# A change to a kernel

A Trainium2 kernel in raw Bass. Each change is traced through the code before it is run; then its result is given, and at the end why.

## The inputs

From the reference program:

~~~python
D_MODEL = 1024
BATCH = 1
SEQ = 1024
DEPTH = 1
DEC_BATCH = 8
DEC_SEQ = 4
PAST_LEN = 8192
PAGE_SIZE = 128
HEAD_DIM = 64
D_A = D_MODEL // 2
N_HEADS_A = D_A // HEAD_DIM
DILATED_PATTERNS = ((128, 1), (512, 4), (2048, 16))
MAX_WINDOW = max(w for w, _ in DILATED_PATTERNS)
BAND_BLOCK = 128
POOL_WINDOWS = (2, 4, 8, 16)
N_POOL_GROUPS = len(POOL_WINDOWS)
D_B = D_MODEL // 4
POOL_GROUP_DIM = D_B // N_POOL_GROUPS
POOL_BUF = max(POOL_WINDOWS) - 1
D_C = D_MODEL // 4
N_HEADS_C = D_C // HEAD_DIM
N_MEM = 256
D_MIX = D_A + D_B + D_C
D_IN = 3 * D_A + D_B + D_C
SPLITS = (D_A, 2 * D_A, 3 * D_A, 3 * D_A + D_B)
N_EXPERT_GROUPS = 4
EXPERTS_PER_GROUP = 8
TOP_K_INNER = 2
D_EXPERT = D_MODEL // 4
DN_ALPHA = (2.0 * DEPTH) ** 0.25
DN_BETA = (8.0 * DEPTH) ** -0.25
LN_EPS = 1e-5
ATTN_SCALE = HEAD_DIM ** -0.5
kernel_name = "hymba_dilated_pool_hmoe_step"
~~~

The reference program's inputs, by name, type and shape:

~~~text
x_prompt: float32 [1, 1024, 1024]
x_sample: float32 [8, 4, 1024]
cache_win_k: float32 [1, 8, 2048, 8, 64]
cache_win_v: float32 [1, 8, 2048, 8, 64]
state_pool: float32 [1, 8, 15, 256]
cache_mem_k: float32 [1, 8, 256, 4, 64]
cache_mem_v: float32 [1, 8, 256, 4, 64]
mem_prompt: float32 [1, 256, 1024]
w_in: float32 [1, 1024, 2048]
w_mem_kv: float32 [1, 1024, 512]
w_pool: float32 [1, 4, 64, 64]
pool_scale: float32 [1, 256]
w_o: float32 [1, 1024, 1024]
ln1_g: float32 [1, 1024]
ln1_b: float32 [1, 1024]
ln2_g: float32 [1, 1024]
ln2_b: float32 [1, 1024]
w_r1: float32 [1, 1024, 4]
b_r1: float32 [1, 4]
w_r2: float32 [1, 4, 1024, 8]
b_r2: float32 [1, 4, 8]
w_gate: float32 [1, 4, 8, 1024, 256]
w_up: float32 [1, 4, 8, 1024, 256]
w_down: float32 [1, 4, 8, 256, 1024]
~~~

## The kernel

This version passes the check below. Parts that the changes do not touch are left out, as marked.

~~~python
from contextlib import ExitStack
import concourse.bass as bass
import numpy as np
from concourse import mybir
F32 = mybir.dt.float32
F32R = mybir.dt.float32r
U32 = mybir.dt.uint32
ALU = mybir.AluOpType
ACT = mybir.ActivationFunctionType
AX = mybir.AxisListType
P = 128
D = 1024
KT = D // P
SEQ = 1024
DB, DT = 8, 4
SMP = DB * DT
TOK = SEQ + SMP
CH = SEQ // P + 1
# ... lines 19 to 25 left out
NG, EPG = 4, 8
NE = NG * EPG
DE = 256
ALPHA = 2.0 ** 0.25
EPS = 1e-5
QS = -(HD ** -0.5)
MASKED = 1e30
# ... lines 33 to 40 left out
CAP = 112
# ... lines 42 to 49 left out
def shape_constants():
# ... lines 51 to 70 left out
    tri = (np.arange(P)[:, None] < np.arange(P)[None, :]).astype(np.float32)
    iota = np.broadcast_to(np.arange(P), (P, P))
# ... lines 73 to 79 left out
        self.eng, self.sem, self.n = eng, sem, 0
# ... lines 81 to 84 left out
def build(nc, I, O):
    ctx = ExitStack()
    with ctx:
        def sem(name):
            return ctx.enter_context(nc.semaphore(name))
        def overlay(name, off, a, b):
            with ExitStack() as place:
                if off:
                    place.enter_context(nc.sbuf_tensor(name + "_before", [P, off], F32))
# ... lines 94 to 107 left out
        PS = ctx.enter_context(nc.psum_tensor("psum", [P, 8 * 512], F32))
        CS = ctx.enter_context(nc.sbuf_tensor("consts", [P, 4 * P + 34 + 2 * CH], F32))
        ST = ctx.enter_context(nc.sbuf_tensor("stats", [P, 420], F32))
        h1_d = nc.dram_tensor("h1_d", [TOK, D], F32, kind="Internal").ap()
        pair_d = nc.dram_tensor("pair_d", [NPAIR, D], F32, kind="Internal").ap()
        def at(off, *dims):
            n = int(np.prod(dims))
            v, = (t[:, off - lo:off - lo + n] for lo, hi, t in arenas if lo <= off and off + n <= hi)
            if len(dims) == 2:
                v = v.rearrange("p (a b) -> p a b", a=dims[0])
            elif len(dims) == 3:
                v = v.rearrange("p (a b c) -> p a b c", a=dims[0], b=dims[1])
            elif len(dims) == 4:
                v = v.rearrange("p (a b c d) -> p a b c d", a=dims[0], b=dims[1], c=dims[2])
            return v
        def bank(n):
            return PS[:, 512 * n:512 * n + 512]
        ident, tri, ones, iota = (CS[:, P * n:P * n + P] for n in range(4))
        pool_inv = CS[:, 4 * P:4 * P + 34].rearrange("p (a b) -> p a b", a=2)
        tok1 = CS[:, 4 * P + 34:4 * P + 34 + CH]
        valid = CS[:, 4 * P + 34 + CH:4 * P + 34 + 2 * CH]
# ... lines 129 to 150 left out
        SA, SBF = at(27024 + 3584, 2, DB, PB + DT), at(31120 + 3584, 2, DB, PB + DT)
        WO = at(27024, KT, D)
# ... lines 153 to 162 stand in the diff
        SIL = [at(8192 + 256 * s, DE) for s in range(2)]
        ACTV = [at(8704 + 256 * s, DE) for s in range(2)]
        AT = [at(15872 + 256 * s, 2, P) for s in range(2)]
        YS = [at(9216 + D * s, D) for s in range(2)]
        OXGT, OSIL = at(20624, KT, P), at(8192, 2, P)
        GB2 = at(0, 2, D)
        YP = [at(off, 2, D) for off in (18576, 20624, 22672, 24720, 27024, 29072, 31120, 33168, 44688)]
        RF = [at(2048 + D * c, D) for c in range(CH)]
        SPARE = at(11264, D)
        MN, DEN, RD = ST[:, 0:96], ST[:, 96:192], ST[:, 192:288]
        SMN, SDEN, SRD = ST[:, 288:291], ST[:, 291:294], ST[:, 294:297]
        BN = ST[:, 300:300 + 24].rearrange("p (c s) -> p c s", c=2)
        MV = ST[:, 330:330 + 4 * CH].rearrange("p (c s) -> p c s", c=CH)
# ... lines 176 to 179 left out
        RT = ctx.enter_context(nc.sbuf_tensor("routing", [P, 72], F32))
        FLAG = at(35300, 1).bitcast(U32)
        CNT, NB = at(35301, NE), at(35333, NE)
        EB = at(35365, BLOCKS).bitcast(U32)
        OPOS, OVAL = at(15872 + 512, 2, CH), at(15872 + 530, 2, CH, 4)
# ... lines 185 to 200 left out
        s_T, s_Td, s_Ta, s_PV, s_OB = sem("s_T"), sem("s_Td"), sem("s_Ta"), sem("s_PV"), sem("s_OB")
# ... lines 202 to 214 stand in the diff
        s_past = sem("s_past")
        s_wh, s_wl = sem("s_wh"), sem("s_wl")
# ... lines 217 to 224 left out
        o_pos, o_eb, o_oh, o_ohx, o_idx = (sem(n) for n in ("o_pos", "o_eb", "o_oh", "o_ohx", "o_idx"))
# ... lines 226 to 231 left out
        def row_sum(c):
# ... lines 233 to 235 left out
            return PS[:, 1024 * (j % 4):1024 * (j % 4) + 1024]
        def summed(eng, c):
            if c % 4:
                eng.wait_ge(s_ysum, PE_SUM.index(c) + 1)
# ... lines 240 to 246 stand in the diff
        W_G = {"q": 0, "k": 1, "v": 2, "u": 3, "m": 4}
        W_SLOT = [0, 1, 0, 1, 0]
# ... lines 249 to 257 left out
        for dest, grp, scale in ((QT, "q", QS), (KTT, "k", 1.0)):
# ... lines 259 to 308 left out
        def wo_parts(k):
            return WO[:, k, :], WOH[:, k, :], WOL[:, k, :]
        def cat_parts(c):
            return tuple(t[:, :, c * P:c * P + rows(c)] for t in (CAT, CATH, CATL))
# ... lines 313 to 350 left out
        def ring_ready(eng, e):
            n = ring_no[e]
            eng.wait_ge(s_ring[n % 2], 16 * sum(ring_dmas(f) for f in ring_user[n % 2:n + 1:2]))
# ... lines 354 to 384 left out
            k = slice(4 * half, 4 * half + 4)
            sp.dma_start(GUF[e % 4][:, k, :], I["w_gu"][e][:, k, :]).then_inc(s_gf[e % 4][half], 16)
# ... lines 387 to 399 stand in the diff
            if n >= 4:
# ... lines 401 to 409 stand in the diff
            xv = I["xT"].rearrange("(k p) n -> p k n", p=P)
            wv = I["w_in"]
            for k in range(KT):
                sp.dma_start(XF[:, k, :], xv[:, k, :]).then_inc(s_xk[k], 16)
                sp.dma_start(WF[0][:, k, :], wv[0][:, k, :]).then_inc(s_xk[k], 16)
                if k == 1:
                    sp.dma_start(CS[:, :], I["c_small"]).then_inc(s_const, 16)
# ... lines 417 to 471 left out
            for v, n in (("ln1_g", 0), ("ln1_b", 1)):
                sp.dma_start(GB[:, n, :], I[v].unsqueeze(0).broadcast_to([P, D])).then_inc(s_gb, 16)
            sp.dma_start(WRT, I["w_r"].rearrange("(k p) e -> p k e", p=P)).then_inc(s_gb, 16)
            sp.dma_start(RT[:, 0:36], I["b_r"].unsqueeze(0).broadcast_to([P, 36])).then_inc(s_gb, 16)
            def store_h1(c):
                sp.wait_ge(s_h1, c + 1)
# ... lines 478 to 505 stand in the diff
                    load_gu(sp, e, half)
                if e >= 5:
                    sp.wait_ge(s_y, e - 4)
                    load_dn(sp, e)
# ... lines 510 to 521 left out
            for v, n in (("ln2_g", 0), ("ln2_b", 1)):
                sp.dma_start(GB2[:, n, :], I[v].unsqueeze(0).broadcast_to([P, D])).then_inc(s_gb2, 16)
# ... lines 524 to 527 left out
            for c in range(CH):
                sp.dma_start(YP[c][0:rows(c), :, :], pr[c * P:c * P + rows(c), :, :]).then_inc(s_yp[c], 16)
            for c in range(CH):
                sp.wait_ge(s_fo, c + 1)
                sp.dma_start(O["y"][c * P:c * P + rows(c), :], RF[c][0:rows(c), :]).then_inc(s_out, 16)
# ... lines 533 to 536 left out
        def _(pe):
            def mm(out, lhsT, rhs, start, stop):
                return nc.tensor.matmul(out, lhsT, rhs, start=start, stop=stop, skip_group_check=True)
# ... lines 540 to 609 left out
            def x_step(e, u):
# ... lines 611 to 619 left out
                elif e[0] == "pool":
                    pe.wait_ge(s_pool, e[1] // 2 + 1)
                    if e[1] < 4:
                        t, hf = e[1] // 2, e[1] % 2
# ... lines 624 to 644 left out
                elif e[0] == "st":
                    _, g, hf = e
# ... lines 647 to 689 left out
            for u in range(NU):
# ... lines 691 to 695 left out
                        values(n - 1)
                for e in extra[u]:
# ... lines 698 to 717 stand in the diff
                for hf in range(2):
                    if c >= 1:
                        pe.wait_ge(s_hte, 2 * (c - 1) + hf + 1)
                    for j in range(4):
                        k = 4 * hf + j
                        last = nc.tensor.transpose(bank(4 + hf)[:, j * P:j * P + m], H1[0:m, c, k * P:k * P + P], ident[0:m, 0:m])
                    last.then_inc(s_ht, 1)
            def router(c):
                m = rows(c)
                if c == 0:
# ... lines 728 to 753 stand in the diff
                    pe.wait_ge(s_xl, 2 * e)
                for hf in range(2):
                    for j in range(4):
                        k = 4 * hf + j
                        last = nc.tensor.transpose(bank(hf)[:, j * P:j * P + CAP], XG[e % 5][0:CAP, k * P:k * P + P], ident[0:CAP, 0:CAP])
# ... lines 759 to 780 left out
            def down(e):
                pe.wait_ge(s_at, e + 1)
                pe.wait_ge(s_wd[e % 5], 16 * (e // 5 + 1))
                for n in range(2):
                    if e:
                        pe.wait_ge(s_yd, 2 * (e - 1) + n + 1)
                    for f in range(2):
                        last = mm(bank(4 + n)[0:CAP, :], AT[e % 2][:, f, 0:CAP], WD[e % 5][:, f, 512 * n:512 * n + 512], f == 0, f == 1)
# ... lines 789 to 794 stand in the diff
                    gather_transposes(e + 1)
                if e:
# ... lines 797 to 799 left out
            with overflow(pe):
                pe.wait_ge(s_yd, 2 * NE)
# ... lines 802 to 808 stand in the diff
                            k = 4 * hf + j
                            last = nc.tensor.transpose(bank(hf)[:, j * P:j * P + P], XG[0][:, k * P:k * P + P], ident)
# ... lines 811 to 836 left out
        def _(act):
            for j in range(splits_of[1][-1] + 1):
                rounded_part(act, j)
            for n in range(1, NPROJ, 2):
                act.wait_ge(s_proj, n + 1)
                proj_out(n, lambda to, src: nc.scalar.activation(to, src, ACT.Copy, scale=proj[n][4])).then_inc(s_pe_a, 1)
# ... lines 843 to 859 left out
            def x_act(e):
                if e in (("ss", 3), ("ss", 7)):
                    g = e[1] // 4
                    act.wait_ge(s_smin, g + 1)
                    nc.scalar.activation(SS[:, g, 0:NK + SMP], SS[:, g, 0:NK + SMP], ACT.Exp, scale=-1.0,
                                         bias=SMN[:, g:g + 1], accum_out=SDEN[:, g:g + 1]).then_inc(s_sexp, 1)
                if e == ("ms",):
                    act.wait_ge(s_smin, 3)
                    nc.scalar.activation(PMS, bank(xbank[e])[:, 0:N_MEM], ACT.Exp, scale=-1.0,
                                         bias=SMN[:, 2:3], accum_out=SDEN[:, 2:3]).then_inc(s_sexp, 1)
            def o_out(u):
# ... lines 871 to 874 left out
                nc.scalar.copy(CAT[:, hp + (0 if kind == "w" else 6), i * P:i * P + P], bank(6 + u % 2)[:, 0:P]).then_inc(s_OB, 1)
            exps(0, 0)
            exps(0, 1)
            for u in range(NU):
# ... lines 879 to 892 left out
                for k in WO_SPLIT_AT.get(u, ()):
# ... lines 894 to 897 left out
                    nc.scalar.copy(high, full).then_inc(s_hi, 1)
            o_out(NU - 1)
            def cat_rounded(c):
                act.wait_ge(s_OB, NU)
                act.wait_ge(s_xe, len(xlist))
                full, high, _ = cat_parts(c)
                nc.scalar.copy(high, full).then_inc(s_hi, 1)
            cat_rounded(0)
            cat_rounded(1)
            def h1t_copy(c):
# ... lines 908 to 933 stand in the diff
                for q in range(4):
# ... lines 935 to 937 left out
                    nc.scalar.copy(GUH[e % 2][:, k, :], GUF[e % 4][:, k, :]).then_inc(s_wh, 1)
            def tokens_rounded(e):
                for hf in range(2):
                    act.wait_ge(s_tp, e * 2 + (hf + 1))
                    if e >= 2:
                        act.wait_ge(s_gu, 2 * (e - 1))
                    nc.scalar.copy(XGH[e % 2][:, 4 * hf:4 * hf + 4, :],
                                   bank(hf).rearrange("p (j n) -> p j n", j=4)[:, :, 0:CAP]).then_inc(s_xh, 1)
            def silu(e):
# ... lines 947 to 949 left out
                nc.scalar.activation(SIL[e % 2][0:CAP, :], bank(2 + e % 2)[0:CAP, 0:DE], ACT.Silu).then_inc(s_sil, 1)
            def active_out(e):
                act.wait_ge(s_tt, e + 1)
                if e >= 2:
# ... lines 954 to 961 stand in the diff
                    active_out(e - 1)
# ... lines 963 to 968 left out
            with overflow(act):
                with act.Fori(0, BLOCKS) as b:
                    for hf in range(2):
                        act.wait_ge(o_tp, b * 2 + (hf + 1))
                        nc.scalar.copy(OXGT[:, 4 * hf:4 * hf + 4, :], bank(hf).rearrange("p (j n) -> p j n", j=4)).then_inc(o_xgt, 1)
# ... lines 974 to 977 left out
            for c in range(CH):
                m = rows(c)
                r, mu, sq, std = row_sum(c)[0:m, :], MV2[0:m, c, 0:1], MV2[0:m, c, 1:2], MV2[0:m, c, 2:3]
# ... lines 981 to 983 left out
                nc.scalar.activation(SPARE[0:m, :], r, ACT.Identity, scale=-1.0 / D, accum_out=mu).then_inc(s_mean2, 1)
                act.wait_ge(s_mean2, c + 1)
                nc.scalar.activation(SPARE[0:m, :], r, ACT.Square, bias=mu, accum_out=sq).then_inc(s_sq2, 1)
                act.wait_ge(s_sq2, c + 1)
                nc.scalar.activation(std, sq, ACT.Sqrt, scale=ALPHA ** 2 / 4 / D, bias=EPSC[0:m, :]).then_inc(s_std2, 1)
        @block.vector
        def _(dve):
# ... lines 991 to 1066 left out
            def normalised(c):
                m = rows(c)
                r, out, mu, std = row_sum(c)[0:m, :], RF[c][0:m, :], MV2[0:m, c, 0:1], MV2[0:m, c, 2:3]
# ... lines 1070 to 1078 left out
            def x_out(e):
# ... lines 1080 to 1084 left out
                elif e[0] == "pool":
                    if e[1] < 4:
                        t, hf = e[1] // 2, e[1] % 2
# ... lines 1088 to 1105 left out
                elif e[0] == "st":
                    _, g, hf = e
# ... lines 1108 to 1151 left out
            for u in range(NU):
# ... lines 1153 to 1172 left out
                for k in WO_SPLIT_AT.get(u, ()):
                    full, high, low = wo_parts(k)
                    dve.wait_ge(s_hi, len(splits) + k + 1)
                    V_.tensor_tensor(low, full, high.bitcast(F32), ALU.subtract).then_inc(s_lo, 1)
            def cat_rest(c):
                full, high, low = cat_parts(c)
                dve.wait_ge(s_hi, len(splits) + KT + c + 1)
# ... lines 1180 to 1285 stand in the diff
                    k = slice(2 * q, 2 * q + 2)
                    V_.tensor_tensor(GUL[e % 4][:, k, :], GUF[e % 4][:, k, :], GUH[e % 2][:, k, :].bitcast(F32), ALU.subtract).then_inc(s_wl, 1)
            def tokens_rest(e):
                for hf in range(2):
                    dve.wait_ge(s_xh, e * 2 + (hf + 1))
                    V_.tensor_tensor(XGL[e % 2][:, 4 * hf:4 * hf + 4, :], bank(hf).rearrange("p (j n) -> p j n", j=4)[:, :, 0:CAP],
                                     XGH[e % 2][:, 4 * hf:4 * hf + 4, :].bitcast(F32), ALU.subtract).then_inc(s_xl, 1)
            def active(e):
# ... lines 1294 to 1296 left out
                V_.tensor_tensor(ACTV[e % 2][0:CAP, :], SIL[e % 2][0:CAP, :], bank(2 + e % 2)[0:CAP, DE:2 * DE], ALU.mult).then_inc(s_av, 1)
            def y_out(e):
                dve.wait_ge(s_y, e + 1)
                if e >= 2:
                    dve.wait_ge(s_ys[e % 2], 16 * (e // 2))
                for n in range(2):
# ... lines 1303 to 1311 stand in the diff
                    weights_rest(e + 1)
                active(e)
# ... lines 1314 to 1317 left out
            with overflow(dve):
# ... lines 1319 to 1321 left out
                def ostep(ins):
                    n_o[0] += 1
                    ins.then_inc(o_pos, 1)
                    dve.wait_ge(o_pos, n_o[0])
# ... lines 1326 to 1333 left out
                ostep(V_.tensor_tensor(OTMP, OPRE[1].unsqueeze(1).broadcast_to([P, BLOCKS, NE]),
                                       iota[:, 0:BLOCKS].unsqueeze(2).broadcast_to([P, BLOCKS, NE]), ALU.is_le))
                ostep(V_.tensor_reduce(RX[:, 0, 0:BLOCKS] if BLOCKS <= NE else RX.rearrange("p c e -> p (c e)")[:, 0:BLOCKS], OTMP, AX.X, ALU.add))
                ostep(V_.tensor_scalar(EB, RX.rearrange("p c e -> p (c e)")[:, 0:BLOCKS], float(NE - 1), None, ALU.min))
                dve.sem_inc(o_eb, 1)
                dve.sem_inc(o_free, 1)
                ostep(V_.tensor_tensor(OPRE[0], OPRE[1], NB, ALU.subtract))
# ... lines 1341 to 1350 stand in the diff
                    ostep(V_.tensor_tensor(OVAL[:, k, :, 2], (v1, v2)[k], valid, ALU.mult))
                    ostep(V_.memset(OVAL[:, k, :, 3], 0.0))
                per_block = 5
                with dve.Fori(0, BLOCKS) as b:
# ... lines 1355 to 1357 left out
                    dve.wait_ge(o_free, b + 1)
                    bstep(V_.tensor_scalar(OPOS, OPOS, float(CAP), None, ALU.subtract), 1)
# ... lines 1360 to 1366 stand in the diff
                    bstep(V_.scalar_tensor_tensor(OPRE[0][:, 0:2], OLF[:, 0:2], -1.0, OPRE[0][:, 0:2], ALU.add, ALU.add), 4)
                    bstep(V_.tensor_copy(OLI, OPRE[0][:, 0:2]), 5)
                    dve.sem_inc(o_idx, 1)
                    dve.wait_ge(o_sil, b + 1)
                    V_.tensor_tensor(AT[0].rearrange("p a n -> p (a n)"), OSIL.rearrange("p a n -> p (a n)"),
                                     bank(2)[:, 256:512], ALU.mult).then_inc(o_at, 1)
                    dve.wait_ge(o_y, b + 1)
                    for n in range(2):
                        h = slice(512 * n, 512 * n + 512)
                        V_.scalar_tensor_tensor(YS[0][:, h], bank(4 + n), OLF[:, 2:3], XG[0][:, h], ALU.mult, ALU.add).then_inc(o_yd, 1)
# ... lines 1377 to 1380 left out
            def own_sum(c):
                dve.wait_ge(s_yp[c], 16)
                y = YP[c][0:rows(c)]
                V_.tensor_tensor(y[:, 0, :], y[:, 0, :], y[:, 1, :], ALU.add).then_inc(s_vsum, 1)
# ... lines 1385 to 1390 left out
        def _(pool):
# ... lines 1392 to 1415 left out
            pool.sem_inc(s_sum, 1)
            sums(US, SA, SBF, PB + DT, sample_ap)
            pool.sem_inc(s_sum, 1)
            pool.wait_ge(s_mix, CH)
# ... lines 1420 to 1423 left out
            pool.wait_ge(s_idx, 1)
            pool.wait_ge(s_h1d, 16 * CH)
            def await_(sem_, count):
                pool.wait_ge(sem_, count)
                pool.sem_inc(s_past, 1)
# ... lines 1429 to 1435 left out
            await_(s_idx, 1)
# ... lines 1437 to 1441 left out
            await_(s_zero, 2)
            gather(2)
# ... lines 1444 to 1449 stand in the diff
            await_(s_yd, 2 * NE)
            scatter(NE - 1)
            with overflow(pool):
                with pool.Fori(0, BLOCKS) as b:
                    await_(o_idx, b + 1)
                    G.indirect_dma_start(XG[0], None, h1_d, bass.IndirectOffsetOnAxis(ap=OLI[:, 0:1], axis=0),
                                         bounds_check=last_token, oob_is_err=False).then_inc(o_g, 16)
                    await_(o_yd, b * 2 + 2)
# ... lines 1458 to 1460 left out
                    pool.sem_inc(o_free, 1)
# ... lines 1462 to 1494 left out
def kernel(**inputs):
# ... lines 1496 to 1499 left out
    ins = {n: nc.dram_tensor(n, a.shape, F32, kind="ExternalInput").ap() for n, a in arrays.items()}
# ... lines 1501 to 1504 left out
~~~

## The check

Each version is built for the chip and then run in the instruction-level simulator with its race detector on. The run must end, and the outputs must be finite and agree with the reference within bounds. A version can fail by a data race, a semaphore race, a deadlock, NaN or inf, wrong values, a read of memory that it has not written, or a refusal by the build. The simulator fills memory that was never written with NaN and refuses most reads of bytes that still belong to an earlier tile. The race detector takes semaphore waits and drains, with what follows from them, as order. Queue order serves between TensorE's matmuls and transposes, except in the row-tile case below; on another engine it does not order a compute instruction's write after an earlier compute instruction's read, whatever the distance. It also counts as data races, when nothing orders them, two engines on one PSUM bank and 32-partition quadrant, reads included; two matmuls from different row tiles of one tiling mode into one bank and quadrant; and two Pool instructions in which different Q7 cores both read or both write the same 16 partitions, the cores being counted from each operand's start partition. A wait on an engine's compute instruction covers its earlier compute instructions. Most reads of SBUF or PSUM bytes last written under another tensor's name are refused, padding included.

## Change 1, to the kernel above

~~~diff
--- before.py
+++ after.py
@@ -153,10 +153,8 @@
         H1 = at(35472, CH, D)
         GB = at(44688, 2, D)
         XR = [at(46736 + D * s, D) for s in range(2)]
-        RB = [at(48784 + D * s, D) for s in range(2)]
-        H1T = [at(50832, KT, P), at(16896, KT, P)]
-        WRT = at(17920, KT, 36)
-        LG = at(13600, CH, 36)
+        H1T = at(50832, KT, P)
+        WRT = at(16896, KT, 36)
         GUF = [at(x, KT, 2 * DE) for x in GU_AT]
         WD = [at(x, 2, D) for x in (11264, 44688, 46736, 48784, 41616)]
         XG = [at(x, D) for x in (31120, 32144, 50832, 35472, 36496)]
@@ -202,13 +200,14 @@
         s_xp, s_xe, s_sexp, s_smin, s_srd = sem("s_xp"), sem("s_xe"), sem("s_sexp"), sem("s_smin"), sem("s_srd")
         s_dve, s_pl = sem("s_dve"), sem("s_pl")
         s_wo = [sem(f"s_wo{i}") for i in range(2)]
-        s_gb, s_mix, s_r = sem("s_gb"), sem("s_mix"), sem("s_r")
+        s_gb, s_mix, s_r, s_mv, s_t = (sem(n) for n in ("s_gb", "s_mix", "s_r", "s_mv", "s_t"))
         s_x = [sem(f"s_x{i}") for i in range(2)]
-        s_std, s_nrm, s_z, s_h1 = sem("s_std"), sem("s_nrm"), sem("s_z"), sem("s_h1")
+        s_std, s_h1 = sem("s_std"), sem("s_h1")
         s_ht, s_hte, s_rt = sem("s_ht"), sem("s_hte"), sem("s_rt")
         s_h1d = sem("s_h1d")
         s_M, s_rank, s_oh, s_ohx, s_idx = sem("s_M"), sem("s_rank"), sem("s_oh"), sem("s_ohx"), sem("s_idx")
         s_rx, s_ra = sem("s_rx"), sem("s_ra")
+        s_pair, s_flag, s_gv, s_gs = (sem(n) for n in ("s_pair", "s_flag", "s_gv", "s_gs"))
         s_gf = [[sem(f"s_gf{i}_{h}") for h in range(2)] for i in range(4)]
         s_wd = [sem(f"s_wd{i}") for i in range(5)]
         s_gx = [sem(f"s_gx{i}") for i in range(5)]
@@ -240,7 +239,7 @@
             else:
                 eng.wait_ge(s_vsum, c // 4 + 1)
         def overflow(eng):
-            eng.wait_ge(s_idx, 1)
+            eng.wait_ge(s_flag, 1)
             return eng.If(eng.value_load(FLAG[0:1, 0:1], min_val=0, max_val=1) > 0)
         def rows(c):
             return P if c < CH - 1 else SMP
@@ -387,13 +386,18 @@
         def load_dn(sp, e):
             sp.dma_start(WD[e % 5], I["w_down"][e]).then_inc(s_wd[e % 5], 16)
         R0 = 13600 + 324
-        RM, RMP = at(R0, CH, NE), at(R0 + 288, CH, NE)
-        RE = [at(R0 + 576, CH, NE), at(R0 + 864, CH, NE)]
-        RL = at(R0 + 1152, CH, NE)
-        RANK = at(17800, CH, NE)
+        RE = [at(17920 + CH * NE * k, CH, NE) for k in range(2)]
+        RVT = [at(17184 + CH * NE * k, CH, NE) for k in range(2)]
+        RVG = [at(R0 + 576 + CH * NE * k, CH, NE) for k in range(2)]
         RX = at(R0 + 1440, CH, NE)
-        RV = at(9216, 2, CH, 96)
-        OH = [at(50832 + P * s, P) for s in range(4)]
+        RM, RMP = ([ST[:, NE * n:NE * n + NE] for n in r] for r in (range(0, 2), range(2, 5)))
+        LX, RL, RS, DOWN = (ST[:, NE * n:NE * n + NE] for n in range(5, 9))
+        ONCE = at(51856, P)
+        L1 = ONCE[:, 0:CH * NG].rearrange("p (c g) -> p c g", c=CH)
+        m1, p1, v1, v2, r1, r2, W2 = (ONCE[:, CH * n:CH * n + CH] for n in range(4, 11))
+        TOPG = ONCE[:, 100:104]
+        OH = [at(48784 + P * n, P) for n in range(16)] + [at(8192 + P * n, P) for n in range(2)]
+        OOH = [at(50832 + P * s, P) for s in range(4)]
         IDX = at(34960, 3 * NE).bitcast(U32)
         IDF = at(35056, 3 * NE)
         def transposed_out(eng, copy, n):
@@ -401,9 +405,6 @@
                 eng.wait_ge(s_PV, n - 3)
             w = 2 * P * len(items[n][1])
             return copy(PTB[n % 4].rearrange("p a b -> p (a b)")[:, 0:w], bank(4 + n % 2)[:, 0:w])
-        G1W = at(35152, 12 * CH)
-        RX1 = at(35260, CH * 4)
-        W2 = G1W[:, 0:CH]
         GS = IDF[:, 2 * NE:3 * NE]
         @block.sync
         def _(sp):
@@ -478,28 +479,29 @@
                 sp.dma_start(h1_d[c * P:c * P + rows(c), :], H1[0:rows(c), c, :]).then_inc(s_h1d, 16)
             for c in range(CH):
                 if c >= 2:
-                    sp.wait_ge(s_r, c - 1)
+                    sp.wait_ge(s_t, c - 1)
                 sp.dma_start(XR[c % 2][0:rows(c), :], I["x"][c * P:c * P + rows(c), :]).then_inc(s_x[c % 2], 16)
                 if COPIES_PROJ + COPIES_RING + c < len(copies):
                     copy_cache(COPIES_PROJ + COPIES_RING + c)
-                if c >= 3:
-                    store_h1(c - 3)
+                if c >= 2:
+                    store_h1(c - 2)
             sp.wait_ge(s_mix, CH)
             for half in range(2):
                 load_gu(sp, 0, half)
+            for c in range(CH - 2, CH):
+                store_h1(c)
             load_dn(sp, 0)
-            for c in range(CH - 3, CH):
-                store_h1(c)
             for e in (1, 2):
                 for half in range(2):
                     load_gu(sp, e, half)
                 load_dn(sp, e)
-            load_dn(sp, 3)
             sp.wait_ge(s_ht, 2 * CH)
             sp.wait_ge(s_h1d, 16 * CH)
             for half in range(2):
                 load_gu(sp, 3, half)
             load_dn(sp, 4)
+            sp.wait_ge(s_gs, 1)
+            load_dn(sp, 3)
             for e in range(4, NE):
                 for half in range(2):
                     sp.wait_ge(s_gu, 2 * (e - 4) + half + 1)
@@ -698,20 +700,20 @@
                     x_step(e, u)
             values(NI - 1)
             pe.wait_ge(s_OB, NU)
-            def mix(c):
-                if c >= 2:
+            def mix(c, n):
+                if n == 0 and c >= 2:
                     pe.wait_ge(s_r, c - 1)
                 m = rows(c)
                 pe.wait_ge(s_lo, len(splits) + KT + c + 1)
-                for n in range(2):
-                    o = PS[0:m, 1024 * (c % 2) + 512 * n:1024 * (c % 2) + 512 * n + 512]
-                    for k in range(KT):
-                        cat_h, cat_l = (t[:, k, :] for t in cat_parts(c)[1:])
-                        wo_h, wo_l = (t[:, 512 * n:512 * n + 512] for t in wo_parts(k)[1:])
-                        mm(o, cat_h, wo_h, k == 0, False)
-                        mm(o, cat_h, wo_l, False, False)
-                        last = mm(o, cat_l, wo_h, False, k == KT - 1)
-                last.then_inc(s_mix, 1)
+                o = PS[0:m, 1024 * (c % 2) + 512 * n:1024 * (c % 2) + 512 * n + 512]
+                for k in range(KT):
+                    cat_h, cat_l = (t[:, k, :] for t in cat_parts(c)[1:])
+                    wo_h, wo_l = (t[:, 512 * n:512 * n + 512] for t in wo_parts(k)[1:])
+                    mm(o, cat_h, wo_h, k == 0, False)
+                    mm(o, cat_h, wo_l, False, False)
+                    last = mm(o, cat_l, wo_h, False, k == KT - 1)
+                if n:
+                    last.then_inc(s_mix, 1)
             def h1_transposes(c):
                 pe.wait_ge(s_h1, c + 1)
                 m = rows(c)
@@ -728,26 +730,50 @@
                     pe.wait_ge(s_gb, 64)
                 pe.wait_ge(s_hte, 2 * c + 2)
                 for k in range(KT):
-                    last = mm(bank(6)[0:m, 36 * c:36 * c + 36], H1T[c % 2][:, k, 0:m], WRT[:, k, :], k == 0, k == KT - 1)
+                    last = mm(bank(6)[0:m, 36 * c:36 * c + 36], H1T[:, k, 0:m], WRT[:, k, :], k == 0, k == KT - 1)
                 last.then_inc(s_rt, 1)
+            def rank(c):
+                pe.wait_ge(s_M, c + 1)
+                m = rows(c)
+                o = bank(7)[0:m, NE * c:NE * c + NE]
+                mm(o, tri[0:m, 0:m], RM[c % 2][0:m, :], True, False)
+                mm(o, ones[:, 0:m], RMP[c % 3], False, True).then_inc(s_rank, 1)
+            def positions(c):
+                m = rows(c)
+                pe.wait_ge(s_oh, 2 * c + 1)
+                mm(bank(2)[:, 0:NE], OH[2 * c][0:m, :], RVT[0][0:m, c, :], c == 0, c == CH - 1)
+                pe.wait_ge(s_oh, 2 * c + 2)
+                mm(bank(2)[:, 0:2 * NE].rearrange("p (a e) -> p a e", a=2), OH[2 * c + 1][0:m, :],
+                   RVT[1][0:m, c, :].unsqueeze(1).broadcast_to([m, 2, NE]), False, c == CH - 1).then_inc(s_ohx, 1)
             for c in range(CH):
-                mix(c)
-                if c >= 1:
+                mix(c, 0)
+                if c:
                     h1_transposes(c - 1)
+                mix(c, 1)
+                if c:
+                    router(c - 1)
                 if c >= 2:
-                    router(c - 2)
+                    rank(c - 2)
+            for c in range(CH - 3):
+                positions(c)
             h1_transposes(CH - 1)
-            router(CH - 2)
             router(CH - 1)
-            pe.wait_ge(s_M, 1)
-            mm(bank(0)[:, 0:CH * NE], tri, RM.rearrange("p c e -> p (c e)"), True, False)
-            mm(bank(0)[:, 0:CH * NE], ones, RMP.rearrange("p c e -> p (c e)"), False, True)
-            mm(bank(0)[:, CH * NE:CH * NE + NE], ones, CNT, True, True).then_inc(s_rank, 1)
-            for n in range(2 * CH):
-                c, k = n // 2, n % 2
-                pe.wait_ge(s_oh, n + 1)
-                last = mm(bank(1)[:, 0:3 * NE], OH[n % 4], RV[:, k, c, :], n == 0, n == 2 * CH - 1)
-                last.then_inc(s_ohx, 1)
+            rank(CH - 2)
+            positions(CH - 3)
+            rank(CH - 1)
+            counts = bank(7)[:, CH * NE:CH * NE + NE]
+            mm(counts, ones, RMP[(CH - 1) % 3], True, False)
+            mm(counts, ones[0:SMP, :], RM[(CH - 1) % 2][0:SMP, :], False, True)
+            positions(CH - 2)
+            positions(CH - 1)
+            def gates():
+                pe.wait_ge(s_gv, 1)
+                for c in range(CH):
+                    m = rows(c)
+                    for k in range(2):
+                        last = mm(bank(7)[:, 320:320 + NE], OH[2 * c + k][0:m, :], RVG[k][0:m, c, :],
+                                  c == 0 and k == 0, c == CH - 1 and k == 1)
+                last.then_inc(s_gs, 1)
             def gather_transposes(e):
                 pe.wait_ge(s_gx[e % 5], 16 * (e // 5 + 1))
                 if e:
@@ -789,6 +815,7 @@
                 last.then_inc(s_y, 1)
             pe.wait_ge(s_idx, 1)
             gather_transposes(0)
+            gates()
             for e in range(NE):
                 gate_up(e)
                 if e + 1 < NE:
@@ -802,7 +829,7 @@
                 with pe.Fori(0, BLOCKS) as b:
                     for n in range(2 * CH):
                         pe.wait_ge(o_oh, b * 2 * CH + (n + 1))
-                        mm(bank(1)[:, 0:4], OH[n % 4], OVAL[:, n % 2, n // 2, :], n == 0, n == 2 * CH - 1).then_inc(o_ohx, 1)
+                        mm(bank(1)[:, 0:4], OOH[n % 4], OVAL[:, n % 2, n // 2, :], n == 0, n == 2 * CH - 1).then_inc(o_ohx, 1)
                     pe.wait_ge(o_g, b * 16 + 16)
                     for hf in range(2):
                         for j in range(4):
@@ -908,26 +935,19 @@
                 m = rows(c)
                 for hf in range(2):
                     act.wait_ge(s_ht, 2 * c + hf + 1)
-                    if c >= 2:
-                        act.wait_ge(s_rt, c - 1)
-                    nc.scalar.copy(H1T[c % 2][:, 4 * hf:4 * hf + 4, 0:m],
+                    if c >= 1:
+                        act.wait_ge(s_rt, c)
+                    nc.scalar.copy(H1T[:, 4 * hf:4 * hf + 4, 0:m],
                                    bank(4 + hf).rearrange("p (j n) -> p j n", j=4)[:, :, 0:m]).then_inc(s_hte, 1)
             for c in range(CH):
                 m = rows(c)
-                act.wait_ge(s_r, c + 1)
+                if c >= 1:
+                    h1t_copy(c - 1)
+                act.wait_ge(s_mv, c + 1)
                 nc.scalar.activation(MV[0:m, c, 2:3], MV[0:m, c, 1:2], ACT.Sqrt, bias=EPSC[0:m, :]).then_inc(s_std, 1)
-                act.wait_ge(s_nrm, c + 1)
-                nc.scalar.activation(H1[0:m, c, :], RB[c % 2][0:m, :], ACT.Identity, scale=MV[0:m, c, 2:3],
-                                     bias=MV[0:m, c, 3:4]).then_inc(s_z, 1)
                 if c + 2 < CH:
                     cat_rounded(c + 2)
-                if c >= 1:
-                    h1t_copy(c - 1)
             h1t_copy(CH - 1)
-            act.wait_ge(s_rx, 1)
-            nc.scalar.activation(RX1, RX1, ACT.Exp).then_inc(s_ra, 1)
-            act.wait_ge(s_rx, 2)
-            nc.scalar.activation(W2, W2, ACT.Exp).then_inc(s_ra, 1)
             def weights_rounded(e):
                 if e >= 2:
                     act.wait_ge(s_gu, 2 * (e - 1))
@@ -954,8 +974,11 @@
                     act.wait_ge(s_y, e - 1)
                 nc.scalar.copy(AT[e % 2][:, :, 0:CAP], bank(6)[:, 0:2 * P].rearrange("p (a n) -> p a n", a=2)[:, :, 0:CAP]).then_inc(s_at, 1)
             weights_rounded(0)
+            act.wait_ge(s_rx, 1)
+            nc.scalar.activation(L1, L1, ACT.Exp).then_inc(s_ra, 1)
+            act.wait_ge(s_rx, 2)
+            nc.scalar.activation(W2, W2, ACT.Exp).then_inc(s_ra, 1)
             weights_rounded(1)
-            act.wait_ge(s_idx, 1)
             tokens_rounded(0)
             for e in range(NE):
                 if e:
@@ -1180,106 +1203,109 @@
                 V_.tensor_tensor(low, full, high.bitcast(F32), ALU.subtract).then_inc(s_lo, 1)
             cat_rest(0)
             cat_rest(1)
-            def affine(c):
-                h = H1[0:rows(c), c, :]
-                dve.wait_ge(s_z, c + 1)
+            def first_norm(c):
+                m = rows(c)
+                x, h = XR[c % 2][0:m, :], H1[0:m, c, :]
+                mu, std = MV[0:m, c, 0:1], MV[0:m, c, 2:3]
+                dve.wait_ge(s_mix, c + 1)
+                dve.wait_ge(s_x[c % 2], 16 * (c // 2 + 1))
+                V_.scalar_tensor_tensor(x, x, ALPHA, PS[0:m, 1024 * (c % 2):1024 * (c % 2) + 1024], ALU.mult, ALU.add).then_inc(s_r, 1)
+                dve.wait_ge(s_r, c + 1)
+                for hf in range(2):
+                    last = V_.bn_stats(BN[0:m, 0, 6 * hf:6 * hf + 6], x[:, 512 * hf:512 * hf + 512])
+                step(last)
+                V_.bn_aggr(MV[0:m, c, 0:2], BN[0:m, 0, :]).then_inc(s_mv, 1)
+                dve.wait_ge(s_mv, c + 1)
                 if c == 0:
                     dve.wait_ge(s_gb, 64)
-                step(V_.tensor_tensor(h, h, GB[0:rows(c), 0, :], ALU.mult))
-                V_.tensor_tensor(h, h, GB[0:rows(c), 1, :], ALU.add).then_inc(s_h1, 1)
+                V_.scalar_tensor_tensor(h, x, mu, GB[0:m, 0, :], ALU.subtract, ALU.mult).then_inc(s_t, 1)
+                dve.wait_ge(s_std, c + 1)
+                step(V_.reciprocal(std, std))
+                dve.wait_ge(s_t, c + 1)
+                V_.scalar_tensor_tensor(h, h, std, GB[0:m, 1, :], ALU.mult, ALU.add).then_inc(s_h1, 1)
+            def chosen(c):
+                m = rows(c)
+                dve.wait_ge(s_rt, c + 1)
+                lg = bank(6)[0:m, 36 * c:36 * c + 36]
+                top, p, a, b = (x[0:m, c:c + 1] for x in (m1, p1, v1, v2))
+                lx, rl, rs, down_, g4 = (x[0:m, :] for x in (LX, RL, RS, DOWN, TOPG))
+                first, second = (RE[k][0:m, c, :] for k in range(2))
+                step(V_.tensor_tensor_reduce(L1[0:m, c, :], lg[:, 0:NG], RT[0:m, 0:NG], 1.0, -3e38, ALU.add, ALU.max, top))
+                step(V_.tensor_tensor(lx, lg[:, NG:36], RT[0:m, NG:36], ALU.add))
+                step(V_.scalar_tensor_tensor(g4, L1[0:m, c, :], top, down_[:, 0:NG], ALU.is_equal, ALU.mult))
+                step(V_.tensor_reduce(p, g4, AX.X, ALU.max))
+                step(V_.tensor_scalar(g4, g4, p, -MASKED, ALU.is_lt, ALU.mult))
+                step(V_.tensor_tensor(rl.rearrange("p (g e) -> p g e", g=NG), lx.rearrange("p (g e) -> p g e", g=NG),
+                                      g4.unsqueeze(2).broadcast_to([m, NG, EPG]), ALU.add))
+                step(V_.tensor_reduce(a, rl, AX.X, ALU.max))
+                step(V_.scalar_tensor_tensor(rs, rl, a, down_, ALU.is_equal, ALU.mult))
+                step(V_.tensor_reduce(p, rs, AX.X, ALU.max))
+                step(V_.tensor_scalar(first, rs, p, None, ALU.is_equal))
+                step(V_.scalar_tensor_tensor(rl, first, -2.0 * MASKED, rl, ALU.mult, ALU.add))
+                step(V_.tensor_reduce(b, rl, AX.X, ALU.max))
+                step(V_.scalar_tensor_tensor(rs, rl, b, down_, ALU.is_equal, ALU.mult))
+                step(V_.tensor_reduce(p, rs, AX.X, ALU.max))
+                step(V_.tensor_scalar(second, rs, p, None, ALU.is_equal))
+                V_.tensor_tensor(RM[c % 2][0:m, :], first, second, ALU.add).then_inc(s_M, 1)
+                if c + 1 < CH:
+                    dve.wait_ge(s_M, c + 1)
+                    step(V_.tensor_tensor(RMP[(c + 1) % 3], RMP[c % 3], RM[c % 2], ALU.add))
+                for k in range(2):
+                    V_.tensor_scalar(RVT[k][0:m, c, :], RE[k][0:m, c, :], tok1[0:m, c:c + 1], None, ALU.mult)
+            def placed(c):
+                m = rows(c)
+                dve.wait_ge(s_rank, c + 1)
+                for k in range(2):
+                    step(V_.tensor_tensor_reduce((LX, RS)[k][0:m, :], RE[k][0:m, c, :], bank(7)[0:m, NE * c:NE * c + NE], 1.0, 0.0,
+                                                 ALU.mult, ALU.add, (r1, r2)[k][0:m, c:c + 1]))
+                for k in range(2):
+                    V_.tensor_scalar(OH[2 * c + k][0:m, :], iota[0:m, :], (r1, r2)[k][0:m, c:c + 1], None, ALU.is_equal).then_inc(s_oh, 1)
+            step(V_.memset(ONCE, 0.0))
+            step(V_.memset(at(17920, 2 * CH * NE), 0.0))
+            step(V_.memset(RMP[0], 0.0))
+            step(V_.tensor_scalar(DOWN, iota[:, 0:NE], -1.0, float(NE), ALU.mult, ALU.add))
             for c in range(CH):
-                m = rows(c)
-                dve.wait_ge(s_mix, c + 1)
-                dve.wait_ge(s_x[c % 2], 16 * (c // 2 + 1))
-                if c >= 2:
-                    dve.wait_ge(s_z, c - 1)
-                step(V_.scalar_tensor_tensor(RB[c % 2][0:m, :], XR[c % 2][0:m, :], ALPHA,
-                                             PS[0:m, 1024 * (c % 2):1024 * (c % 2) + 1024], ALU.mult, ALU.add))
-                for hf in range(2):
-                    last = V_.bn_stats(BN[0:m, 0, 6 * hf:6 * hf + 6], RB[c % 2][0:m, 512 * hf:512 * hf + 512])
-                step(last)
-                V_.bn_aggr(MV[0:m, c, 0:2], BN[0:m, 0, :]).then_inc(s_r, 1)
-                dve.wait_ge(s_std, c + 1)
-                step(V_.reciprocal(MV[0:m, c, 2:3], MV[0:m, c, 2:3]))
-                V_.scalar_tensor_tensor(MV[0:m, c, 3:4], MV[0:m, c, 0:1], -1.0, MV[0:m, c, 2:3], ALU.mult, ALU.mult).then_inc(s_nrm, 1)
-                affine(c)
+                first_norm(c)
                 if c + 2 < CH:
                     cat_rest(c + 2)
-            step(V_.memset(LG, 0.0))
-            dve.wait_ge(s_rt, CH)
-            step(V_.tensor_copy(LG[:, 0:8, :].rearrange("p c e -> p (c e)"), bank(6)[:, 0:288]))
-            step(V_.tensor_copy(LG[0:SMP, 8, :], bank(6)[0:SMP, 288:324]))
-            dve.wait_ge(s_gb, 64)
-            step(V_.tensor_tensor(LG, LG, RT[:, 0:36].unsqueeze(1).broadcast_to([P, CH, 36]), ALU.add))
-            L1 = LG[:, :, 0:NG]
-            rx1 = RX1.rearrange("p (c e) -> p c e", c=CH)
-            m1, p1, v1, v2, r1, r2 = (G1W[:, CH * n:CH * n + CH] for n in range(1, 7))
-            g4 = [at(R0 + 1728, CH, 4), at(R0 + 1764, CH, 4)]
+                if c >= 1:
+                    chosen(c - 1)
+                if c >= 2:
+                    placed(c - 2)
+            chosen(CH - 1)
+            placed(CH - 2)
+            placed(CH - 1)
             def wide(x, n):
                 return x.unsqueeze(2).broadcast_to([P, CH, n])
-            def first_max(out, vals, top, n, scratch):
-                down_ = CS[:, 3 * P:3 * P + n].unsqueeze(1).broadcast_to([P, CH, n])
-                step(V_.tensor_reduce(top, vals, AX.X, ALU.max))
-                step(V_.tensor_tensor(scratch, vals, wide(top, n), ALU.is_equal))
-                step(V_.tensor_scalar(out, scratch, -1000.0, 1000.0, ALU.mult, ALU.add))
-                step(V_.tensor_tensor(out, out, down_, ALU.add))
-                step(V_.tensor_reduce(p1, out, AX.X, ALU.min))
-                step(V_.tensor_tensor(out, out, wide(p1, n), ALU.is_equal))
-            first_max(g4[0], L1, m1, NG, g4[1])
-            step(V_.tensor_tensor(rx1, L1, wide(m1, NG), ALU.subtract))
+            dve.wait_ge(s_ohx, CH)
+            empty, pair = RS, RL
+            step(V_.tensor_scalar(empty, bank(2)[:, 0:NE], 0.0, 1e6, ALU.is_equal, ALU.mult))
+            V_.scalar_tensor_tensor(IDX[:, 0:NE], bank(2)[:, 0:NE], -1.0, empty, ALU.add, ALU.add).then_inc(s_idx, 1)
+            step(V_.tensor_tensor(L1, L1, wide(m1, NG), ALU.subtract))
             dve.sem_inc(s_rx, 1)
-            step(V_.tensor_scalar(g4[0], g4[0], 1.0, MASKED, ALU.subtract, ALU.mult))
-            step(V_.tensor_tensor(RL.rearrange("p c (g e) -> p c g e", g=NG), LG[:, :, NG:36].rearrange("p c (g e) -> p c g e", g=NG),
-                                  g4[0].unsqueeze(3).broadcast_to([P, CH, NG, EPG]), ALU.add))
-            first_max(RE[0], RL, v1, NE, RX)
-            step(V_.tensor_scalar(RX, RE[0], -2.0 * MASKED, None, ALU.mult))
-            step(V_.tensor_tensor(RL, RL, RX, ALU.add))
-            first_max(RE[1], RL, v2, NE, RX)
-            for k in range(2):
-                step(V_.tensor_tensor(RE[k], RE[k], wide(valid, NE), ALU.mult))
-            step(V_.tensor_tensor(RM, RE[0], RE[1], ALU.add))
-            step(V_.memset(RMP[:, 0, :], 0.0))
-            for c in range(1, CH):
-                step(V_.tensor_tensor(RMP[:, c, :], RMP[:, c - 1, :], RM[:, c - 1, :], ALU.add))
-            step(V_.tensor_tensor(CNT, RMP[:, CH - 1, :], RM[:, CH - 1, :], ALU.add))
-            dve.sem_inc(s_M, 1)
             step(V_.tensor_tensor(W2, v2, v1, ALU.subtract))
             dve.sem_inc(s_rx, 1)
-            dve.wait_ge(s_ra, 1)
-            step(V_.tensor_reduce(p1, rx1, AX.X, ALU.add))
-            step(V_.reciprocal(p1, p1))
-            dve.wait_ge(s_ra, 2)
-            step(V_.tensor_scalar(v1, W2, 1.0, None, ALU.add))
-            step(V_.reciprocal(v1, v1))
-            step(V_.scalar_tensor_tensor(v1, v1, 2.0 / ALPHA, p1, ALU.mult, ALU.mult))
-            step(V_.tensor_tensor(v2, v1, W2, ALU.mult))
-            for k in range(2):
-                step(V_.tensor_tensor(RV[:, k, :, 0:NE], RE[k], wide(tok1, NE), ALU.mult))
-                step(V_.scalar_tensor_tensor(RV[:, k, :, NE:2 * NE], RE[k], float(k * TOK), RV[:, k, :, 0:NE], ALU.mult, ALU.add))
-                step(V_.tensor_tensor(RV[:, k, :, 2 * NE:3 * NE], RE[k], wide((v1, v2)[k], NE), ALU.mult))
-            dve.wait_ge(s_rank, 1)
-            for k in range(2):
-                step(V_.tensor_tensor(RX, RE[k], bank(0)[:, 0:CH * NE].rearrange("p (c e) -> p c e", c=CH), ALU.mult))
-                step(V_.tensor_reduce((r1, r2)[k], RX, AX.X, ALU.add))
-            if CAP < P:
-                for x in (r1, r2):
-                    step(V_.tensor_scalar(m1, x, float(CAP), 1e6, ALU.is_ge, ALU.mult))
-                    step(V_.tensor_tensor(x, x, m1, ALU.add))
-            for n in range(2 * CH):
-                c, k = n // 2, n % 2
-                if n >= 4:
-                    dve.wait_ge(s_ohx, n - 3)
-                V_.tensor_scalar(OH[n % 4], iota, (r1, r2)[k][:, c:c + 1], None, ALU.is_equal).then_inc(s_oh, 1)
-            step(V_.tensor_copy(RANK.rearrange("p c e -> p (c e)"), bank(0)[:, 0:CH * NE]))
-            step(V_.tensor_copy(CNT, bank(0)[:, CH * NE:CH * NE + NE]))
-            step(V_.tensor_reduce(NB[:, 0:1], CNT, AX.X, ALU.max))
-            step(V_.tensor_scalar(FLAG, NB[:, 0:1], float(CAP), None, ALU.is_gt))
-            dve.wait_ge(s_ohx, 2 * CH)
-            step(V_.tensor_copy(IDF[:, :], bank(1)[:, 0:3 * NE]))
-            step(V_.tensor_scalar(RX[:, 0:2, :].rearrange("p a b -> p (a b)"), IDF[:, 0:2 * NE], 0.0, 1e6, ALU.is_equal, ALU.mult))
-            step(V_.scalar_tensor_tensor(IDF[:, 0:2 * NE], IDF[:, 0:2 * NE], -1.0, RX[:, 0:2, :].rearrange("p a b -> p (a b)"), ALU.add, ALU.add))
-            step(V_.tensor_copy(IDX[:, 0:2 * NE], IDF[:, 0:2 * NE]))
-            dve.sem_inc(s_idx, 1)
+            step(V_.tensor_scalar(pair, bank(2)[:, NE:2 * NE], 0.0, float(TOK), ALU.is_gt, ALU.mult))
+            step(V_.scalar_tensor_tensor(pair, bank(2)[:, 0:NE], -1.0, pair, ALU.add, ALU.add))
+            V_.tensor_tensor(IDX[:, NE:2 * NE], pair, empty, ALU.add).then_inc(s_pair, 1)
+            def gate_values():
+                dve.wait_ge(s_ra, 1)
+                step(V_.tensor_reduce(p1, L1, AX.X, ALU.add))
+                step(V_.reciprocal(p1, p1))
+                dve.wait_ge(s_ra, 2)
+                step(V_.tensor_scalar(v1, W2, 1.0, None, ALU.add))
+                step(V_.reciprocal(v1, v1))
+                step(V_.scalar_tensor_tensor(v1, v1, 2.0 / ALPHA, p1, ALU.mult, ALU.mult))
+                step(V_.tensor_tensor(v2, v1, W2, ALU.mult))
+                for k in range(2):
+                    step(V_.tensor_tensor(RVG[k], RE[k], wide((v1, v2)[k], NE), ALU.mult))
+                dve.sem_inc(s_gv, 1)
+            def gates_out():
+                dve.wait_ge(s_gs, 1)
+                step(V_.tensor_copy(GS, bank(7)[:, 320:320 + NE]))
+                step(V_.tensor_copy(CNT, bank(7)[:, CH * NE:CH * NE + NE]))
+                step(V_.tensor_reduce(NB[:, 0:1], CNT, AX.X, ALU.max))
+                V_.tensor_scalar(FLAG, NB[:, 0:1], float(CAP), None, ALU.is_gt).then_inc(s_flag, 1)
             def weights_rest(e):
                 for q in range(4):
                     dve.wait_ge(s_wh, 4 * e + q + 1)
@@ -1303,9 +1329,12 @@
                     h = slice(512 * n, 512 * n + 512)
                     V_.scalar_tensor_tensor(YS[e % 2][0:CAP, h], bank(4 + n)[0:CAP, :], GS[0:CAP, e:e + 1], XG[e % 5][0:CAP, h],
                                             ALU.mult, ALU.add).then_inc(s_yd, 1)
+            gate_values()
             weights_rest(0)
             tokens_rest(0)
             for e in range(NE):
+                if e == 1:
+                    gates_out()
                 if e >= 2:
                     y_out(e - 2)
                 if e + 1 < NE:
@@ -1341,10 +1370,8 @@
                 for k in range(2):
                     ostep(V_.tensor_tensor(RX, RE[k], OPRE[0].unsqueeze(1).broadcast_to([P, CH, NE]), ALU.mult))
                     ostep(V_.tensor_reduce(m1, RX, AX.X, ALU.add))
-                    ostep(V_.tensor_tensor(RX, RE[k], RANK, ALU.mult))
-                    ostep(V_.tensor_reduce(p1, RX, AX.X, ALU.add))
-                    ostep(V_.scalar_tensor_tensor(OPOS[:, k, :], m1, float(CAP), p1, ALU.mult, ALU.add))
-                    ostep(V_.tensor_scalar(p1, p1, float(CAP), -1e6, ALU.is_lt, ALU.mult))
+                    ostep(V_.scalar_tensor_tensor(OPOS[:, k, :], m1, float(CAP), (r1, r2)[k], ALU.mult, ALU.add))
+                    ostep(V_.tensor_scalar(p1, (r1, r2)[k], float(CAP), -1e6, ALU.is_lt, ALU.mult))
                     ostep(V_.tensor_tensor(OPOS[:, k, :], OPOS[:, k, :], p1, ALU.add))
                     ostep(V_.tensor_tensor(OVAL[:, k, :, 0], tok1, valid, ALU.mult))
                     ostep(V_.scalar_tensor_tensor(OVAL[:, k, :, 1], valid, float(k * TOK), OVAL[:, k, :, 0], ALU.mult, ALU.add))
@@ -1360,7 +1387,7 @@
                     for n in range(2 * CH):
                         if n >= 4:
                             dve.wait_ge(o_ohx, b * 2 * CH + (n - 3))
-                        V_.tensor_scalar(OH[n % 4], iota, OPOS[:, n % 2, n // 2:n // 2 + 1], None, ALU.is_equal).then_inc(o_oh, 1)
+                        V_.tensor_scalar(OOH[n % 4], iota, OPOS[:, n % 2, n // 2:n // 2 + 1], None, ALU.is_equal).then_inc(o_oh, 1)
                     dve.wait_ge(o_ohx, b * 2 * CH + 2 * CH)
                     bstep(V_.tensor_copy(OLF, bank(1)[:, 0:4]), 2)
                     bstep(V_.tensor_scalar(OPRE[0][:, 0:2], OLF[:, 0:2], 0.0, 1e6, ALU.is_equal, ALU.mult), 3)
@@ -1444,6 +1471,8 @@
             for e in range(NE):
                 if e + 3 < NE:
                     gather(e + 3)
+                if e == 1:
+                    await_(s_pair, 1)
                 if e:
                     await_(s_yd, 2 * e)
                     scatter(e - 1)
~~~

### Trace

1. Hunks in order.
- Layout: RB, LG, RANK, RV, G1W go. H1T becomes one buffer at 50832 (1024 floats). WRT moves to 16896, RVT to 17184, RE to 17920, RVG to 14500. RM, RMP, LX, RL, RS, DOWN overlay ST[:, 0:288]. ONCE sits at 51856, OH has 18 slots (48784 up, 8192 up), OOH at 50832.
- Semaphores: s_mv, s_t, s_pair, s_flag, s_gv, s_gs are new; s_nrm, s_z go; `overflow` waits on s_flag.
- SP: XR reload waits on s_t; store_h1 one chunk earlier; `load_dn(sp, 3)` behind s_gs.
- PE: mix split in halves; rank (bank 7), positions (bank 2), counts and gates (bank 7).
- ACT: h1t_copy before the Sqrt; the two Exp move behind `weights_rounded(0)`; `act.wait_ge(s_idx, 1)` goes.
- DVE: first_norm, chosen (reads bank 6), placed (reads bank 7), gate_values, gates_out.
- Pool: `await_(s_pair, 1)` at e == 1.

2. XR and banks 0 to 3. `first_norm` updates x in place; its last read is the s_t instruction. SP waits `s_t, c - 1` before reloading XR[c % 2]: for c = 2, s_t 1 is chunk 0's. `mix(c, 0)` waits `s_r, c - 1`, the PSUM read of chunk c-2, which covers both halves. Closed by those two waits.

3. H1T and banks 4, 5. h1t_copy(c) waits `s_rt, c`, that is router(c-1); router(c) waits `s_hte, 2 * c + 2`; the transposes wait on s_hte of the previous chunk. One buffer suffices.

4. Bank 6: router(c) writes columns 36c, chosen(c) reads them. Can router(c) overlap chosen(c-1)? DVE order is first_norm(c), chosen(c-1), placed(c-2). router(c) needs h1t_copy(c), which needs h1_transposes(c), which needs only s_h1 c+1 from first_norm(c); chosen(c-1) comes after that. PE order gives more: trip c ends with rank(c-2), waiting `s_M, c - 1`, which is chosen(c-2). So by that wait router(c), in trip c+1, follows chosen(c-2). The other waits in trip c+1: `s_r, c` is first_norm(c-1); `s_lo` for cat_rest(c+1), issued in DVE trip c-1. The ACT path: h1t_copy(c) stands in ACT trip c+1, after `s_mv, c + 1` of trip c, again first_norm(c).

5. Step 4 with numbers, c = 1. router(1) is in PE trip 2. Before it: mix(2,0) with s_r 1 and cat_rest(2), h1_transposes(1) with s_h1 2, mix(2,1), s_hte 4. No rank stands in trips 0 and 1. chosen(0) stands in DVE trip 1 after first_norm(1) and cat_rest(3); its first two instructions read `bank(6)[0:m, 0:36]`. h1t_copy(1) waits s_ht 3 and 4 and s_rt 1, after ACT's s_mv 2 and cat_rounded(3). None of these is raised by an instruction after chosen(0)'s reads; the first such increment that PE awaits is s_M 1, in rank(0), after router(1). In the other direction chosen(0) waits only s_rt 1, router(0). So the matmul writes to columns 36:72 and the DVE reads of columns 0:36 have no order, on bank 6, all four quadrants. The Trainium skill, PSUM — Partial Sum Buffer, states that two engines on one bank and quadrant collide even at disjoint columns, and the check counts this pair as a race. Lines 728 to 729 end in the printed `pe.wait_ge(s_gb, 64)` under `if c == 0`, so router holds no further wait. The removed code read bank 6 once, after `dve.wait_ge(s_rt, CH)`.

6. Does a wait on cat_rest close it? mix(2, n) waits `len(splits) + KT + 3`, cat_rest(2), issued in DVE trip 0. cat_rest(4) comes after chosen(0), but only mix(4) waits for it. For router(c) the mix is c+1, whose cat_rest is two DVE trips before chosen(c-1)'s trip plus one, i.e. trip c-1, ahead of chosen(c-2). The gap stays open on every trip from c = 1 to 7. At the tail, router(8) follows positions(0..5), s_oh 12 from placed(5) in DVE trip 7, and s_h1 9; chosen(7) is after first_norm(8): open too.

7. Bank 7: rank(c) writes columns 32c, placed(c) reads. rank(1) waits s_M 2, chosen(1). In DVE trip 2 the order is chosen(1), placed(0). So rank(1), in PE trip 3, may run with placed(0). Earlier in PE trip 3, h1_transposes(2) waits s_h1 3, before placed(0). mix(3) needs cat_rest(3), DVE trip 1. router(2) needs h1t_copy(2), after s_mv 3. Nothing covers placed(0). A second unordered pair. At the tail rank(8) follows positions(6), s_oh 14, placed(6), while placed(7) follows chosen(8): open; the counts matmuls are likewise unordered with placed(8).

8. Rank inputs. `RMP[(c + 1) % 3]` is written after s_M c+1 and read by rank(c+1) after s_M c+2, covered. RM[c % 2] is rewritten in chosen(c+2), after placed(c) waited s_rank c+1: DVE trip c+2 holds placed(c), chosen(c+2) is in trip c+3. Closed. rank(8) contracts over 32 rows, then 128, into one group; whether the builder counts those as different row tiles is not printed, and both start at partition 0.

9. Bank 2 positions. positions(0) starts bank 2 after mix(8,1) in queue order; odd chunks use banks 2 and 3, the last being chunk 7, whose read (s_r 8) is covered: rank(6) waited s_M 7, after first_norm(7). Columns 32:64 are first written with start False after the first_mm cleared the bank, so they overwrite.

10. Liveness. ACT trip c: h1t_copy(c-1) needs s_ht from transposes of c-1, which need s_h1 c, which needs s_std c from ACT trip c-1. chosen(c-1) needs router(c-1), after mix(c,1) and h1t_copy(c-1); mix(c) needs cat_rest(c) from DVE trip c-2. rank(c-2) needs chosen(c-2) from DVE trip c-1. Each chain points backwards. Later, gates needs s_gv, which needs s_ra 2 behind `weights_rounded(0)`, whose waits are loads issued before SP's s_gs wait. gate_up's waits are left out.

11. Remaining overlays. OH at 48784 to 50832 is WD[3]; `sp.wait_ge(s_gs, 1)` guards it. OH[16], OH[17] at 8192 are SIL[0]; silu(0) follows gate_up(0), after gates in PE order. RE rows above 32 of chunk 8 come from the memset of 17920; L1, v1, v2 from the ONCE memset. The arena ends and earlier users of ST[:, 0:288] and 17184 to 18496 are left out.

12. Weighing. The unordered pair router(1) and chosen(0) on bank 6 lacks an order on every schedule and arises in the second chunk; the bank 7 pair follows one trip later. No printed operand shows a refusal by the build, though these `tensor_tensor_reduce` calls and the broadcast moving operand are new, and no wait cycle appeared. The forecast is a PSUM bank conflict reported as a data race.

Verdict before the run: it fails with a data race (chance of passing: 7 in 100).

### Result

The version failed with a data race.

~~~text
PsumBankConflict: PSUM bank conflict (core 0): PE WRITE(psum) and the earlier DVE READ(psum) both use PSUM bank 6, partitions 0-31, and nothing orders them: the earlier instruction is DVE instruction #556 and engine PE is only synchronized with DVE instructions through #552.
Prior Instruction I-8485 : DVE TensorTensor wait:S[s_dve]>=28 out=[dt.float32@stats_set+160:[[420, 128], [1, 32]]] in=[dt.float32@psum_set+3076:[[4096, 128], [1, 32]], dt.float32@routing_set+4:[[72, 128], [1, 32]]] op=AluOpType.add  update:S[s_dve]++1
Current Instruction I-3585 :  PE Matmult wait:S[s_hte]>=4 out=[dt.float32@psum_set+3108:[[4096, 128], [1, 36]]] in=[dt.float32@front_set+16896:[[18576, 128], [1, 36]], dt.float32@back_set+23808:[[24960, 128], [1, 128]]] start_tensor_calc=True stop_tensor_calc=False tile_size=(128, 128) tile_position=(0, 0) 
~~~

## Trying a fix

Steps 4 and 5 found this: DVE #556 is `chosen(0)`'s `lx` read at column 4 of bank 6, the PE write at column 36 is `router(1)`, synchronized only through #552. Step 7's bank 7 pairs, counts included, need the same cure: each write must follow the previous chunk's reads.

~~~diff
--- before.py
+++ after.py
@@ -730,4 +730,6 @@
                     pe.wait_ge(s_gb, 64)
                 pe.wait_ge(s_hte, 2 * c + 2)
+                if c:
+                    pe.wait_ge(s_M, c)
                 for k in range(KT):
                     last = mm(bank(6)[0:m, 36 * c:36 * c + 36], H1T[:, k, 0:m], WRT[:, k, :], k == 0, k == KT - 1)
@@ -735,4 +737,6 @@
             def rank(c):
                 pe.wait_ge(s_M, c + 1)
+                if c:
+                    pe.wait_ge(s_oh, 2 * c)
                 m = rows(c)
                 o = bank(7)[0:m, NE * c:NE * c + NE]
@@ -762,9 +766,9 @@
             positions(CH - 3)
             rank(CH - 1)
+            positions(CH - 2)
+            positions(CH - 1)
             counts = bank(7)[:, CH * NE:CH * NE + NE]
             mm(counts, ones, RMP[(CH - 1) % 3], True, False)
             mm(counts, ones[0:SMP, :], RM[(CH - 1) % 2][0:SMP, :], False, True)
-            positions(CH - 2)
-            positions(CH - 1)
             def gates():
                 pe.wait_ge(s_gv, 1)
~~~

`router(c)` now follows `chosen(c-1)` by `s_M`, `rank(c)` follows `placed(c-1)` by `s_oh`, and the counts follow `placed(8)` through `positions(8)`. Every new wait is for a DVE step that, of PE's work, needs only earlier work, so no cycle appears. `RM` and `RMP` are not rewritten before the counts. The risk left is a fault hidden so far, in overlays whose other users are left out, or in the 32-row matmuls; that keeps the odds moderate. Chance of passing: 77 in 100.

The patched version passed the check.

The pass confirms the three parts together: `pe.wait_ge(s_M, c)`, `pe.wait_ge(s_oh, 2 * c)` and the counts behind `positions(CH - 1)`; no run tested the bank 7 parts alone, and the patched version was not run on a chip. The patch cures the fault by real order. It gives up the overlap of `router(c)` with `chosen(c-1)` up to its `s_M` increment, also with that function's steps between its last read of bank 6 and that increment.

## Why change 1 failed

The rule comes from the check and from the Trainium skill, PSUM — Partial Sum Buffer: two engines may not use one bank and quadrant unordered, even at disjoint columns. The earlier kernel had the same matmul into bank 6, but read the bank only after `dve.wait_ge(s_rt, CH)`.

A chip can be harmed too: by that page an overlap in time raises a collision error and the reader mostly gets wrong values (not run on a chip).

The trace in hindsight. The forecast was right. Step 5 decided it, with the reported pair. router is printed in full, so step 5 needed no inference about its waits. Its line reference slips: line 728 is `pe.wait_ge(s_gb, 64)` and line 729 is the `s_hte` wait. Its word "once" is loose too: the removed code read bank 6 by two `tensor_copy` instructions, both after `dve.wait_ge(s_rt, CH)`. The bank 7 fault of step 7 was not reported, since the run stopped first; the patched version orders each pair named there.

The result settles step 12's doubt: the build accepted `tensor_tensor_reduce` and the broadcast operand. The pass of the patched version, which keeps those lines, clears for the checker step 8's two-height group in rank(8) and the points of steps 10 and 11 that rested on left-out lines.

To carry over. When a change moves a PSUM read from after a loop into the loop, chunk by chunk at different columns of one bank, check that the matmul of chunk c is ordered, by its own wait or through other waits, after the read of chunk c-1. Disjoint columns of one bank and quadrant give no protection.
